# A change to a kernel

A Trainium2 kernel in Tile. Each change is traced through the code before it is run; then its result is given, and at the end why.

## The inputs

From the reference program:

~~~python
D_MODEL = 2048
BATCH = 1
SEQ = 256
DEPTH = 1
HEAD_DIM = 128
N_HEADS_A = 8
N_HEADS_B = 8
D_A = N_HEADS_A * HEAD_DIM
D_B = N_HEADS_B * HEAD_DIM
D_MIX = D_A + D_B
IDX_HEADS = 16
IDX_DIM = 64
DSA_TOPK_MAX = 256
MOBA_BLOCK = 256
MOBA_TOPK_MAX = 3
DSA_Q_CHUNK = 64
MOBA_Q_CHUNK = 16
RMS_EPS = 1e-6
NEG_INF = -1e30
COL_WIDTHS = [D_A, D_A, D_A, D_A,
              IDX_HEADS * IDX_DIM, IDX_DIM, IDX_HEADS,
              D_B, D_B, D_B, D_B]
D_IN = sum(COL_WIDTHS)
COL_SPLITS = [int(s) for s in np.cumsum(COL_WIDTHS)[:-1]]
kernel_name = "hybrid_dsa_moba_adaln_block"
_drawn_inputs = setup_inputs
def setup_inputs(seed: int = 0) -> dict:
    key = jax.random.key(seed)
    ks = jax.random.split(key, 12)
    nrm = jax.random.normal
    x = nrm(ks[0], (BATCH, SEQ, D_MODEL), jnp.float32)
    c = nrm(ks[1], (BATCH, D_MODEL), jnp.float32)
    w_ada = nrm(ks[2], (DEPTH, D_MODEL, 3 * D_MODEL), jnp.float32) * (0.5 * D_MODEL ** -0.5)
    b_ada = 0.01 * nrm(ks[3], (DEPTH, 3 * D_MODEL), jnp.float32)
    g_norm = 1.0 + 0.02 * nrm(ks[4], (DEPTH, D_MODEL), jnp.float32)
    w_in = nrm(ks[5], (DEPTH, D_MODEL, D_IN), jnp.float32) * D_MODEL ** -0.5
    q_norm_a = 1.0 + 0.02 * nrm(ks[6], (DEPTH, HEAD_DIM), jnp.float32)
    k_norm_a = 1.0 + 0.02 * nrm(ks[7], (DEPTH, HEAD_DIM), jnp.float32)
    k_norm_idx = 1.0 + 0.02 * nrm(ks[8], (DEPTH, IDX_DIM), jnp.float32)
    q_norm_b = 1.0 + 0.02 * nrm(ks[9], (DEPTH, HEAD_DIM), jnp.float32)
    k_norm_b = 1.0 + 0.02 * nrm(ks[10], (DEPTH, HEAD_DIM), jnp.float32)
    w_out = nrm(ks[11], (DEPTH, D_MIX, D_MODEL), jnp.float32) * D_MIX ** -0.5
    return {"x": x, "c": c, "w_ada": w_ada, "b_ada": b_ada, "g_norm": g_norm, "w_in": w_in,
            "q_norm_a": q_norm_a, "k_norm_a": k_norm_a, "k_norm_idx": k_norm_idx,
            "q_norm_b": q_norm_b, "k_norm_b": k_norm_b, "w_out": w_out}
def setup_inputs(seed=0):
    import zlib
    import numpy as np
    out = dict(_drawn_inputs(seed))
    spreads = {}
    factors = {'b_ada': 7.178,
     'g_norm': 5.366,
     'q_norm_a': 8.0,
     'k_norm_a': 8.0,
     'k_norm_idx': 7.349,
     'q_norm_b': 8.0,
     'k_norm_b': 8.0}
    for name, (base, spread) in spreads.items():
        noise = np.random.default_rng([zlib.crc32(name.encode()), seed]).standard_normal(out[name].shape)
        drawn = base * np.exp(spread * noise) if base else spread * noise
        out[name] = __import__('jax').numpy.asarray(drawn.astype(out[name].dtype))
    for name, factor in factors.items():
        out[name] = (out[name] * factor).astype(out[name].dtype)
    return out
~~~

## The kernel

This version passes the check below.

~~~python
from contextlib import ExitStack, contextmanager
import concourse.bass as bass
import concourse.tile as tile
from concourse import mybir
from concourse.masks import make_identity
from concourse._compat import with_exitstack
F32 = mybir.dt.float32
F32R = mybir.dt.float32r
AF = mybir.ActivationFunctionType
ALU = mybir.AluOpType
P = 128
L = 256
D = 2048
KT = D // P
DIN = 9296
HD = 128
EPS = 1e-6
BIG = 2.56e32
NEG = -1e30
DONE = -3e38
TOPK = 64
COLS = {
    "i0": (4096, 384), "i1": (4480, 384), "i2": (4864, 336),
    "qa0": (0, 512), "qa1": (512, 512), "ka0": (1024, 512), "ka1": (1536, 512),
    "va0": (2048, 512), "va1": (2560, 512), "za0": (3072, 512), "za1": (3584, 512),
    "qb0": (5200, 512), "qb1": (5712, 512), "kb0": (6224, 512), "kb1": (6736, 512),
    "vb0": (7248, 512), "vb1": (7760, 512), "zb0": (8272, 512), "zb1": (8784, 512),
}
QUADS = ["b0", "b1", "a0", "a1"]
FINAL = ["i2", "i0", "i1"] + [c + q for q in QUADS for c in "zqkv"]
ORDER = ([c + q for q in QUADS[1:] for c in "zqkv"] + ["i2", "i0", "i1"] + [c + QUADS[0] for c in "zqkv"])
EDGES = [0, 1] + list(range(2, KT + 1, 2))
CHUNKS = list(zip(EDGES, EDGES[1:]))
NC = len(CHUNKS)
ADA_AT, ADA_FIRST, ADA_GAP, ADA_LAG, GATE_AT, GATE_GAP = 4, 4, 5.5, 2, 150, 8
NO_WAIT = mybir.DependencyInfo(mybir.DependencyClass.NoSync, mybir.DependencyReason.DATA)
@with_exitstack
def hybrid_block(ctx: ExitStack, tc: tile.TileContext, x, cols, w_ada_t, w_in, w_out, out):
    nc = tc.nc
    consts = ctx.enter_context(tc.tile_pool(name="consts", bufs=1))
    hp = ctx.enter_context(tc.tile_pool(name="hp", bufs=27))
    up = ctx.enter_context(tc.tile_pool(name="up", bufs=37))
    rawp = ctx.enter_context(tc.tile_pool(name="rawp", bufs=4))
    wsp = ctx.enter_context(tc.tile_pool(name="wsp", bufs=4))
    work = ctx.enter_context(tc.tile_pool(name="work", bufs=2))
    psum = ctx.enter_context(tc.tile_pool(name="psum", bufs=1, space=bass.MemoryType.PSUM))
    def u_tile(name, dt=F32, shape=(P, 512)):
        return up.tile(list(shape), dt, tag="u", name=name)
    def h_tile(name, dt=F32):
        return hp.tile([P, L], dt, tag="h", name=name)
    def mm_tile(name):
        return psum.tile([P, 512], F32, tag="mm", bufs=4, name=name)
    def ps_tile(tag, name):
        return psum.tile([P, 512], F32, tag=tag, bufs=1, name=name)
    last_on = {}
    @contextmanager
    def in_order():
        traced = nc.cur_bb.bb.instructions
        n = len(traced)
        yield
        for ins in traced[n:]:
            if ins.engine in last_on:
                tc.add_manual_dep(ins, last_on[ins.engine].name, NO_WAIT, reason="in_order")
            last_on[ins.engine] = ins
    cc = consts.tile([P, 85], F32, name="cc")
    nc.sync.dma_start(cc, cols)
    ident = consts.tile([P, P], F32, name="ident")
    make_identity(nc, ident)
    mhalf = consts.tile([P, 8], F32, name="mhalf")
    nc.vector.memset(mhalf, -0.5)
    dist_i = work.tile([P, 384], mybir.dt.int32, name="dist_i", tag="at", bufs=4)
    nc.gpsimd.iota(dist_i[:, :P], pattern=[[-1, P]], base=0, channel_multiplier=1)
    nc.gpsimd.iota(dist_i[:, P:], pattern=[[-1, L]], base=P, channel_multiplier=1)
    dist = consts.tile([P, 384], F32, name="dist")
    nc.vector.tensor_copy(dist, dist_i)
    sc = consts.tile([P, 384], F32, name="sc")
    nc.gpsimd.memset(sc, 0.0)
    for lo, n, b in ((0, P, 0), (P, L, P)):
        for tl, fill in ((dist, BIG), (sc, NEG)):
            nc.gpsimd.affine_select(out=tl[:, lo:lo + n], in_=tl[:, lo:lo + n], pattern=[[-1, n]],
                                    compare_op=ALU.is_ge, fill=fill, base=b, channel_multiplier=1)
    dista = consts.tile([P, 384], F32, name="dista")
    c_col, bmod, gcol, bgate = cc[:, 0:16], cc[:, 16:48], cc[:, 48:64], cc[:, 69:85]
    kidx_col = cc[:, 68:69]
    s_col = consts.tile([P, 16], F32, name="s_col")
    tnh = consts.tile([P, 16], F32, name="tnh")
    nc.scalar.activation(tnh, c_col, AF.Tanh, scale=0.5)
    nc.vector.scalar_tensor_tensor(s_col, tnh, 1.0, c_col, op0=ALU.add, op1=ALU.mult)
    nc.vector.tensor_scalar(s_col, s_col, 0.5, None, op0=ALU.mult)
    s_row = consts.tile([P, D], F32, name="s_row")
    for n in range(4):
        pt = mm_tile(f"pts{n}")
        for k in range(4):
            nc.tensor.transpose(pt[:, k * P:(k + 1) * P], s_col[:, 4 * n + k:4 * n + k + 1].to_broadcast([P, P]),
                                ident)
        with in_order():
            nc.vector.tensor_copy(s_row[:, n * 512:(n + 1) * 512], pt)
    for k0, k1 in CHUNKS:
        one = bmod[:, k0 + k1:2 * k1]
        nc.gpsimd.tensor_scalar(one, one, 1.0, None, op0=ALU.add)
    gneg = {}
    for i, g in enumerate("ab"):
        gt = consts.tile([P, 1], F32, name=f"gneg{g}")
        nc.vector.scalar_tensor_tensor(gt, cc[:, 64 + 2 * i:65 + 2 * i], -(HD ** -0.5),
                                       cc[:, 65 + 2 * i:66 + 2 * i], op0=ALU.mult, op1=ALU.mult)
        gneg[g] = gt
    def rsqrt(dst, ssq, n):
        nc.gpsimd.tensor_scalar(dst, ssq, 1.0 / n, EPS, op0=ALU.mult, op1=ALU.add)
        nc.gpsimd.tensor_tensor(dst, dst, mhalf[:, :dst.shape[1]], op=ALU.pow)
    w_in_r = w_in.rearrange("(k p) n -> p k n", p=P)
    w_out_r = w_out.rearrange("(k p) n -> p k n", p=P)
    loads = []
    def ada_loads(c):
        ls = [dict(kind="ada", c=c, col=s * KT + k, to=("mod", c, s * (k1 - k0) + k - k0), h=(0, D))
              for k0, k1 in [CHUNKS[c]] for k in range(k0, k1) for s in range(2)]
        ls[-1]["end"] = c
        return ls
    def w_load(src, g, c0, w, kts, kset, first, last, start, final):
        return dict(kind="w", src=src, g=g, c0=c0, w=w, kts=kts, kset=kset, first=first, last=last,
                    start=start, final=final)
    loads += ada_loads(0)
    half = dict(loads[-1])
    loads[-1]["h"], half["h"], half["to"] = (0, D // 2), (D // 2, D), ("mod", 0, "half")
    del loads[-1]["end"]
    loads.append(half)
    ada = [ld for c in range(1, NC) for ld in ada_loads(c)]
    gates = [dict(kind="ada", col=2 * KT + j, to=("gate", j // 4, j % 4), h=(0, D)) for j in range(KT)]
    for n in range(4):
        gates[4 * n + 3]["end"] = NC + n
    known, ready = CHUNKS[0][1], []
    pos = {g: 0 for g in ORDER}
    n_kt, ada_at, gate_at = 0, ADA_AT, GATE_AT
    def between():
        nonlocal ada_at, gate_at
        if ada and n_kt >= ada_at:
            for _ in range(ADA_FIRST if ada_at == ADA_AT else 1):
                ld = ada.pop(0)
                loads.append(ld)
                if "end" in ld:
                    ready.append((n_kt + ADA_LAG, CHUNKS[ld["end"]][1]))
            ada_at += ADA_GAP
        elif gates and n_kt >= gate_at:
            loads.append(gates.pop(0))
            gate_at += GATE_GAP
    turn = list(ORDER)
    while turn:
        while ready and (ready[0][0] <= n_kt or known == pos[turn[0]]):
            known = ready.pop(0)[1]
            if known == KT:
                turn.sort(key=FINAL.index)
        g = turn.pop(0)
        c0, w = COLS[g]
        seg0, end = pos[g], known
        assert end > seg0
        gs = [c + g[1:] for c in "zqkv"]
        if g[0] == "z" and end == seg0 + 1 and [pos[o] for o in gs] == 4 * [seg0]:
            between()
            turn = [o for o in turn if o not in gs]
            members = [w_load(w_in_r, o, COLS[o][0], 512, [seg0], "h", True, True, seg0 == 0, end == KT)
                       for o in gs]
            loads.append(dict(kind="quad", quad=g[1:], k=seg0, members=members))
            n_kt += 4
            for o in gs:
                pos[o] = end
                if end < KT:
                    turn.append(o)
            continue
        for k in range(seg0, end, 4):
            n = min(4, end - k)
            between()
            loads.append(w_load(w_in_r, g, c0, w, list(range(k, k + n)), "h", k == seg0, k + n == end,
                                seg0 == 0, end == KT))
            n_kt += n * w / 512
        pos[g] = end
        if end < KT:
            turn.append(g)
    loads += gates
    yk = {"b0": range(8, 12), "b1": range(12, 16), "a0": range(0, 4), "a1": range(4, 8)}
    seq = [(0, QUADS[:3]), (1, QUADS[:3]), (0, QUADS[3:]), (1, QUADS[3:]), (2, QUADS), (3, QUADS)]
    for n, qs in seq:
        for q in qs:
            loads.append(w_load(w_out_r, f"o{n}", n * 512, 512, list(yk[q]), "y", q == QUADS[0],
                                q == QUADS[-1], True, True))
    n_start = 2 * CHUNKS[0][1] + 1
    loads.insert(n_start - 1, loads.pop(n_start))
    n_issued = 0
    late = []
    def issue(upto):
        nonlocal n_issued
        while n_issued < min(upto, len(loads)):
            ld = loads[n_issued]
            raw = rawp.tile([P, 2048], F32, tag="raw", name=f"raw{n_issued}")
            if ld["kind"] == "ada":
                h0, h1 = ld["h"]
                ld["v"] = raw[:, :h1 - h0]
                nc.sync.dma_start(ld["v"], w_ada_t[ld["col"] * P:(ld["col"] + 1) * P, h0:h1])
                while late:
                    nc.sync.dma_start(*late.pop(0))
            elif ld["kind"] == "quad":
                q, k = ld["quad"], ld["k"]
                base, off = 0 if q[0] == "a" else COLS["qb0"][0], 512 * int(q[1])
                v = raw.rearrange("p (c n) -> p c n", n=512)
                src = w_in[k * P:(k + 1) * P, base:base + 4096].rearrange("p (c n) -> p c n", n=1024)
                first_c = (COLS[ld["members"][0]["g"]][0] - base - off) // 1024
                if n_issued == n_start - 1:
                    nc.sync.dma_start(v[:, first_c:first_c + 1, :], src[:, first_c:first_c + 1, off:off + 512])
                    rest = [(lo, hi) for lo, hi in ((first_c + 1, 4), (0, first_c)) if hi > lo]
                    late.extend((v[:, lo:hi, :], src[:, lo:hi, off:off + 512]) for lo, hi in rest)
                else:
                    nc.sync.dma_start(v, src[:, :, off:off + 512])
                for m in ld["members"]:
                    c = (COLS[m["g"]][0] - base - off) // 1024
                    m["v"] = v[:, c:c + 1, :]
            else:
                kts, w = ld["kts"], ld["w"]
                v = raw[:, :len(kts) * w].rearrange("p (k n) -> p k n", n=w)
                nc.sync.dma_start(v, ld["src"][:, kts[0]:kts[-1] + 1, ld["c0"]:ld["c0"] + w])
                ld["v"] = v
            n_issued += 1
    mod = {}
    def gemv(ld):
        kind, c, i = ld["to"]
        if (kind, c) not in mod:
            mod[kind, c] = work.tile([P, 8], F32, name=f"m{kind}{c}", tag="m" + kind)
        i = 7 if i == "half" else i
        h0, h1 = ld["h"]
        nc.vector.tensor_tensor_reduce(out=ld["v"], in0=ld["v"], in1=s_row[:, h0:h1], scale=1.0, scalar=0.0,
                                       op0=ALU.mult, op1=ALU.add, accum_out=mod[kind, c][:, i:i + 1])
        if "end" in ld:
            ada_done.append(ld["end"])
    ada_done = []
    subs = []
    for li, ld in enumerate(loads):
        for m in ld.get("members", [ld] if ld["kind"] == "w" else []):
            n = len(m["kts"])
            parts = [(o, min(o + 2, n)) for o in range(0, n, 2)]
            for o, e in parts:
                subs.append(dict(li=li, ld=m, o=o, e=e, first=m["first"] and o == 0, last=m["last"] and e == n))
    next_load = 0
    def cast_hi(j):
        nonlocal next_load
        if j >= len(subs):
            return
        sb = subs[j]
        while next_load <= sb["li"]:
            issue(next_load + 4)
            if loads[next_load]["kind"] == "ada":
                gemv_todo.append(loads[next_load])
            next_load += 1
        flush_gemv()
        ld = sb["ld"]
        v = ld["v"][:, sb["o"]:sb["e"], :]
        n, w = v.shape[1], v.shape[2]
        hi = wsp.tile([P, 2, 512], F32R, tag="wh", name=f"wh{j}")
        nc.scalar.activation(hi[:, :n, :w], v, AF.Copy)
        sb["hi"] = hi
    def cast_lo(j):
        if j >= len(subs):
            return
        sb = subs[j]
        v = sb["ld"]["v"][:, sb["o"]:sb["e"], :]
        n, w = v.shape[1], v.shape[2]
        lo = wsp.tile([P, 2, 512], F32R, tag="wl", name=f"wl{j}")
        nc.vector.tensor_tensor(lo[:, :n, :w], v, sb["hi"][:, :n, :w].bitcast(F32), op=ALU.subtract)
        sb["lo"] = lo
    gemv_todo = []
    def flush_gemv():
        while gemv_todo:
            gemv(gemv_todo.pop(0))
    issue(1)
    xt = []
    for t in range(2):
        for j in range(4):
            xx = u_tile(f"x_{t}_{j}")
            nc.sync.dma_start(xx, x[t * P:(t + 1) * P, j * 512:(j + 1) * 512])
            xt.append(xx)
    ssx = consts.tile([P, 8], F32, name="ssx")
    rx = consts.tile([P, 2], F32, name="rx")
    def x_norm(t):
        for j in range(4):
            junk = work.tile([P, 512], F32, name=f"junkx{t}{j}", tag="big", bufs=2)
            with in_order():
                nc.scalar.activation(junk, xt[4 * t + j], AF.Square, accum_out=ssx[:, 4 * t + j:4 * t + j + 1])
        r = rx[:, t:t + 1]
        with in_order():
            nc.vector.tensor_reduce(r, ssx[:, 4 * t:4 * t + 4], axis=mybir.AxisListType.X, op=ALU.add)
            rsqrt(r, r, D)
    def x_scale(j):
        for t in range(2):
            if j == 0 and t == 1:
                nc.gpsimd.tensor_scalar(xt[4 * t + j], xt[4 * t + j], rx[:, t:t + 1], 0.0, op0=ALU.mult, op1=ALU.add)
            else:
                nc.scalar.activation(xt[4 * t + j], xt[4 * t + j], AF.Copy, scale=rx[:, t:t + 1])
    xnT, ptx = {}, {}
    def x_transpose(k2):
        pt = ptx[k2] = ps_tile(("tr", "s", "pt", "pv")[k2 % 4], f"ptx{k2}")
        for t in range(2):
            for i in range(2):
                k = 2 * k2 + i
                nc.tensor.transpose(pt[:, i * L + t * P:i * L + (t + 1) * P],
                                    xt[4 * t + k // 4][:, (k % 4) * P:(k % 4 + 1) * P], ident)
    def x_gain(k):
        xnT[k] = h_tile(f"xnT{k}")
        nc.scalar.activation(xnT[k], ptx[k // 2][:, k % 2 * L:(k % 2 + 1) * L], AF.Copy, scale=gcol[:, k:k + 1])
    hhi, hlo = {}, {}
    def start_mod():
        m = 2 * CHUNKS[0][1] - 1
        ss = mod["mod", 0]
        nc.vector.tensor_tensor(ss[:, :m], ss[:, :m], bmod[:, :m], op=ALU.add)
    def build_h(b):
        k0, k1 = CHUNKS[b]
        n = k1 - k0
        ss = mod["mod", b]
        if b == 0:
            m = 2 * n - 1
            nc.vector.scalar_tensor_tensor(ss[:, m:m + 1], ss[:, 7:8], ss[:, m:m + 1], bmod[:, m:m + 1],
                                           op0=ALU.add, op1=ALU.add)
        else:
            nc.vector.tensor_tensor(ss[:, :2 * n], ss[:, :2 * n], bmod[:, 2 * k0:2 * k1], op=ALU.add)
        for i in range(n):
            k = k0 + i
            sh, am = ss[:, i:i + 1], ss[:, n + i:n + i + 1]
            hhi[k] = h_tile(f"hhi{k}", F32R)
            if b == 0:
                nc.scalar.activation(hhi[k], xnT[k], AF.Identity, bias=sh, scale=am)
                nc.vector.tensor_scalar(xnT[k], xnT[k], am, sh, op0=ALU.mult, op1=ALU.add)
            else:
                nc.scalar.activation(xnT[k], xnT[k], AF.Identity, bias=sh, scale=am)
                nc.scalar.activation(hhi[k], xnT[k], AF.Copy)
            hlo[k] = h_tile(f"hlo{k}", F32R)
            nc.vector.tensor_tensor(hlo[k], xnT[k], hhi[k].bitcast(F32), op=ALU.subtract)
        yield 0
    gate_bc = {}
    def build_gate(n):
        gz = mod["gate", n]
        nc.vector.tensor_tensor(gz[:, :4], gz[:, :4], bgate[:, 4 * n:4 * n + 4], op=ALU.add)
        pm = ps_tile("pv", f"pgate{n}")
        for k in range(4):
            nc.tensor.transpose(pm[:, k * P:(k + 1) * P], gz[:, k:k + 1].to_broadcast([P, P]), ident)
        gate_bc[n] = u_tile(f"gate{n}")
        nc.scalar.activation(gate_bc[n], pm, AF.Copy)
        yield 0
    proj = {}
    quad = {}
    yT = {}
    kiT = consts.tile([P, L], F32, name="kiT")
    w2 = consts.tile([P, 32], F32, name="w2")
    sm = consts.tile([P, 64], F32, name="sm")
    def idx_k():
        for t in range(2):
            src = proj["i2", t]
            junk = work.tile([P, P], F32, name=f"junki{t}", tag="junk")
            nc.scalar.activation(junk[:, :64], src[:, 256:320], AF.Square, accum_out=sm[:, t:t + 1])
            nc.vector.tensor_scalar(w2[:, 16 * t:16 * t + 16], src[:, 320:336], 2.0 ** -5, None, op0=ALU.mult)
        rsqrt(sm[:, 2:4], sm[:, 0:2], 64)
        yield 0
        kk = work.tile([P, 384], F32, name="kk", tag="at", bufs=4)
        for t in range(2):
            for j in range(2):
                nc.scalar.activation(kk[:, t * P + j * 64:t * P + j * 64 + 64], proj["i2", t][:, 256:320],
                                     AF.Copy, scale=sm[:, 2 + t:3 + t])
        yield 0
        pt = ps_tile("pt", "ptk")
        for t in range(2):
            nc.tensor.transpose(pt[:, t * P:(t + 1) * P], kk[:, t * P:(t + 1) * P], ident)
        nc.scalar.activation(kiT, pt[:, :L], AF.Copy, scale=kidx_col)
        yield 0
    def idx_pair(p):
        yield ("need", [f"i{p // 3}"])
        g, c = f"i{p // 3}", (p % 3) * P
        pt = ps_tile("tr", f"ptq{p}")
        for t in range(2):
            nc.tensor.transpose(pt[:, t * P:(t + 1) * P], proj[g, t][:, c:c + P], ident)
        qi = work.tile([P, L], F32, name=f"qi{p}", tag="qi")
        nc.scalar.activation(qi, pt[:, :L], AF.Copy)
        yield 0
        for j in range(2):
            h = 2 * p + j
            ps = ps_tile("s" if j == 0 else "pv", f"lg{h}")
            r0 = 64 * j
            nc.tensor.matmul(ps[:, :P], qi[r0:r0 + 64, :P], kiT[r0:r0 + 64, :P], start=True, stop=True)
            nc.tensor.matmul(ps[:, P:384], qi[r0:r0 + 64, P:], kiT[r0:r0 + 64, :], start=True, stop=True)
            rl = work.tile([P, 384], F32, name=f"rl{h}", tag="at", bufs=4)
            nc.scalar.activation(rl, ps[:, :384], AF.Relu)
            for t, lo, hi in ((0, 0, P), (1, P, 384)):
                nc.vector.scalar_tensor_tensor(sc[:, lo:hi], rl[:, lo:hi], w2[:, 16 * t + h:16 * t + h + 1],
                                               sc[:, lo:hi], op0=ALU.mult, op1=ALU.add)
        yield 0
    def idx_top():
        m8 = work.tile([P, 16], F32, name="m8", tag="m8")
        for r in range(TOPK // 8):
            for t, lo, hi in ((0, 0, P), (1, P, 384)):
                nc.vector.max(m8[:, 8 * t:8 * t + 8], sc[:, lo:hi])
            for t, lo, hi in ((0, 0, P), (1, P, 384)):
                nc.vector.match_replace(out=sc[:, lo:hi], in_to_replace=m8[:, 8 * t:8 * t + 8],
                                        in_values=sc[:, lo:hi], imm_value=DONE)
            yield 0
        nc.vector.tensor_scalar(dista, sc, DONE * 0.5, BIG, op0=ALU.is_ge, op1=ALU.mult)
        nc.vector.tensor_tensor(dista, dista, dist, op=ALU.add)
        yield 0
    def chain(*gs):
        for g in gs:
            yield from g
    def prep(q, c):
        ssq = quad.setdefault((q, c), work.tile([P, 16], F32, name=f"ss{c}{q}", tag="ss", bufs=3))
        for t in range(2):
            for h in range(4):
                junk = work.tile([P, P], F32, name=f"j{c}{q}{t}{h}", tag="junk")
                nc.scalar.activation(junk, proj[c + q, t][:, h * HD:(h + 1) * HD], AF.Square,
                                     accum_out=ssq[:, 4 * t + h:4 * t + h + 1])
        rsqrt(ssq[:, 8:16], ssq[:, 0:8], HD)
        yield 1
        for t in range(2):
            for h in range(4):
                s = proj[c + q, t][:, h * HD:(h + 1) * HD]
                nc.scalar.activation(s, s, AF.Copy, scale=ssq[:, 8 + 4 * t + h:9 + 4 * t + h])
        yield 0
    def prep_z(q):
        for t in range(2):
            z = proj["z" + q, t]
            th = work.tile([P, 512], F32, name=f"th{q}{t}", tag="big", bufs=2)
            nc.scalar.activation(th, z, AF.Tanh, scale=0.5)
            nc.vector.scalar_tensor_tensor(z, th, 1.0, z, op0=ALU.add, op1=ALU.mult)
            yield 0
    def head(q, h):
        hs = slice(h * HD, (h + 1) * HD)
        hid = int(q[1]) * 4 + h
        name = f"{q}{h}"
        pt = ps_tile("tr", "tr" + name)
        for i, c in enumerate("qk"):
            for t in range(2):
                nc.tensor.transpose(pt[:, i * L + t * P:i * L + (t + 1) * P], proj[c + q, t][:, hs], ident)
        qk = work.tile([P, 512], F32, name="qk" + name, tag="qk", bufs=2)
        nc.vector.tensor_copy(qk[:, :L], pt[:, :L])
        nc.scalar.activation(qk[:, L:], pt[:, L:], AF.Copy, scale=gneg[q[0]])
        nb = work.tile([P, 384], F32, name="nb" + name, tag="nb", bufs=2)
        nc.gpsimd.tensor_scalar(nb, dista if q[0] == "a" else dist, 2.0 ** -(hid + 1), 0.0,
                                op0=ALU.mult, op1=ALU.add)
        yield 1
        ps = ps_tile("s", "s" + name)
        nc.tensor.matmul(ps[:, :P], qk[:, :P], qk[:, L:L + P], start=True, stop=True)
        nc.tensor.matmul(ps[:, P:384], qk[:, P:L], qk[:, L:], start=True, stop=True)
        ns = work.tile([P, 384], F32, name="ns" + name, tag="at", bufs=4)
        st = work.tile([P, 8], F32, name="st" + name, tag="st", bufs=4)
        for t, lo, hi in ((0, 0, P), (1, P, 384)):
            nc.vector.tensor_tensor_reduce(out=ns[:, lo:hi], in0=ps[:, lo:hi], in1=nb[:, lo:hi], scale=1.0,
                                           scalar=3e38, op0=ALU.add, op1=ALU.min, accum_out=st[:, t:t + 1])
        for t, lo, hi in ((0, 0, P), (1, P, 384)):
            nc.scalar.activation(ns[:, lo:hi], ns[:, lo:hi], AF.Exp, bias=st[:, t:t + 1], scale=-1.0,
                                 accum_out=st[:, 2 + t:3 + t])
        yield 1
        yield ("need", ["prepz" + q, "v" + q])
        pp = ps_tile("pt", "pt" + name)
        for i in range(3):
            nc.tensor.transpose(pp[:, i * P:(i + 1) * P], ns[:, i * P:(i + 1) * P], ident)
        pT = work.tile([P, 384], F32, name="pT" + name, tag="pT", bufs=2)
        nc.scalar.activation(pT, pp[:, :384], AF.Copy)
        nc.vector.reciprocal(st[:, 4:6], st[:, 2:4])
        for t in range(2):
            z = proj["z" + q, t][:, hs]
            nc.vector.tensor_scalar(z, z, st[:, 4 + t:5 + t], None, op0=ALU.mult)
        yield 1
        pv = ps_tile("pv", "pv" + name)
        nc.tensor.matmul(pv[:, :L], proj["v" + q, 0][:, hs], pT[:, :L], start=True, stop=False,
                         skip_group_check=True)
        nc.tensor.matmul(pv[:, P:L], proj["v" + q, 1][:, hs], pT[:, L:], start=False, stop=True,
                         skip_group_check=True)
        for t in range(2):
            nc.tensor.transpose(pv[:, L + t * P:L + (t + 1) * P], proj["z" + q, t][:, hs], ident)
        yg = work.tile([P, 512], F32, name="yg" + name, tag="yg", bufs=1)
        nc.scalar.activation(yg[:, :L], pv[:, L:], AF.Copy, scale=0.5)
        nc.vector.tensor_tensor(yg[:, L:], pv[:, :L], yg[:, :L], op=ALU.mult)
        k = (0 if q[0] == "a" else 8) + hid
        y = u_tile(f"yT{k}", F32R, (P, 2, L))
        nc.scalar.activation(y[:, 0, :], yg[:, L:], AF.Copy)
        nc.vector.tensor_tensor(y[:, 1, :], yg[:, L:], y[:, 0, :].bitcast(F32), op=ALU.subtract)
        yT[k] = y
        yield 0
    class Bg:
        def __init__(self):
            self.tasks = []
            self.done = set()
            self.now = 0
        def add(self, gen, mark=None, after=()):
            self.tasks.append(dict(gen=gen, mark=mark, at=self.now, need=set(after)))
        def step(self, budget):
            self.now += 1
            for t in list(self.tasks):
                if budget <= 0:
                    break
                if t["at"] > self.now or not t["need"] <= self.done:
                    continue
                if self.advance(t):
                    budget -= 1
        def advance(self, t):
            try:
                r = next(t["gen"])
            except StopIteration:
                self.tasks.remove(t)
                if t["mark"]:
                    self.done.add(t["mark"])
                return False
            if isinstance(r, tuple):
                t["need"] = set(r[1])
                if t["need"] <= self.done:
                    return self.advance(t)
                return True
            t["at"] = self.now + 1 + r
            return True
        def drain(self, mark):
            while mark not in self.done:
                n = len(self.done)
                before = self.now
                self.now += 1
                for t in list(self.tasks):
                    if t["need"] <= self.done:
                        self.advance(t)
                        if mark in self.done:
                            break
                assert self.now - before < 1000
    bg_q = Bg()
    LA = 2
    def start_gemv(i):
        nonlocal next_load
        issue(i + 4)
        with in_order():
            gemv(loads[i])
        next_load = i + 1
    for i in range(n_start - 1):
        start_gemv(i)
        if i == 0:
            x_norm(0)
            x_norm(1)
            with in_order():
                x_scale(0)
                x_transpose(0)
    issue(n_start + 4)
    next_load = n_start
    with in_order():
        cast_hi(0)
        cast_lo(0)
        x_gain(0)
        start_mod()
        x_scale(1)
        for k in range(1, CHUNKS[0][1]):
            x_gain(k)
    start_gemv(n_start)
    with in_order():
        for k2 in range(1, 4):
            x_transpose(k2)
        for _ in build_h(0):
            pass
    ada_done.remove(0)
    with in_order():
        for j in range(1, LA):
            cast_hi(j)
            cast_lo(j)
        for k in range(CHUNKS[0][1], 4):
            x_gain(k)
        x_scale(2)
        x_scale(3)
    acc_ps = {}
    n_heads = 0
    started = set()
    def evac(ld):
        g, w = ld["g"], ld["w"]
        if ld["kset"] == "h":
            for t in range(2):
                ps = acc_ps.pop((g, t))
                if ld["start"]:
                    proj[g, t] = u_tile(f"p_{g}_{t}")
                    nc.scalar.activation(proj[g, t][:, :w], ps[:, :w], AF.Copy)
                else:
                    nc.vector.tensor_tensor(proj[g, t][:, :w], ps[:, :w], proj[g, t][:, :w], op=ALU.add)
        else:
            n = int(g[1])
            for t in range(2):
                ps = acc_ps.pop((g, t))
                o = xr[n, t]
                w = 256 if n == 3 and t == 1 else 512
                for c in range(0, 512, w):
                    tmp = work.tile([P, 512], F32, name=f"o{n}{t}{c}", tag="big", bufs=2)
                    nc.vector.tensor_tensor(tmp[:, :w], ps[:, c:c + w], gate_bc[n][:, c:c + w], op=ALU.mult)
                    nc.vector.tensor_tensor(o[:, c:c + w], tmp[:, :w], o[:, c:c + w], op=ALU.add)
                    nc.sync.dma_start(out[t * P:(t + 1) * P, n * 512 + c:n * 512 + c + w], o[:, c:c + w])
    xr = {}
    pend = []
    since = 99
    def start_heads(gap):
        nonlocal since
        since += 1
        live = len([1 for tk in bg_q.tasks if tk["mark"] and tk["mark"].startswith("hd")])
        if pend and live < 3 and since >= gap:
            q, h = pend[0]
            need = {"prepq" + q, "prepk" + q} | ({"top"} if q[0] == "a" else set())
            if need <= bg_q.done:
                pend.pop(0)
                bg_q.add(head(q, h), f"hd{q}{h}")
                since = 0
    def group_done(g):
        if g[0] == "i":
            bg_q.done.add(g)
        if g == "i2":
            bg_q.add(chain(idx_k(), *[idx_pair(p) for p in (6, 7, 0, 1, 2, 3, 4, 5)], idx_top()), "top")
        if g[0] in "qk" and g[1] in "ab":
            bg_q.add(prep(g[1:], g[0]), "prep" + g)
        if g[0] == "k" and g[1] in "ab":
            pend.extend((g[1:], h) for h in range(4))
        if g[0] == "v":
            bg_q.done.add(g)
        if g[0] == "z":
            bg_q.add(prep_z(g[1:]), "prepz" + g[1:])
    total = len(subs)
    for j in range(total):
        sb = subs[j]
        ld = sb["ld"]
        if 1 <= j <= 4:
            with in_order():
                x_transpose(3 + j)
                for k in range(3 * j + 1, 3 * j + 4):
                    x_gain(k)
        if ld["kset"] == "h":
            for c, (k0, k1) in enumerate(CHUNKS[1:], 1):
                if k0 <= ld["kts"][-1] and k0 not in hhi:
                    bg_q.drain(f"h{c}")
        if ld["kset"] == "y" and "xload" not in started:
            started.add("xload")
            for n in range(4):
                for t in range(2):
                    xr[n, t] = u_tile(f"xr{n}{t}")
                    nc.scalar.dma_start(xr[n, t], x[t * P:(t + 1) * P, n * 512:(n + 1) * 512])
        cast_hi(j + LA)
        cast_lo(j + LA)
        for c in ada_done:
            if c < NC:
                bg_q.add(build_h(c), f"h{c}")
            else:
                bg_q.add(build_gate(c - NC), f"gate{c - NC}")
        ada_done.clear()
        w = ld["w"]
        g = ld["g"]
        if sb["first"]:
            for t in range(2):
                acc_ps[g, t] = mm_tile(f"mm_{ld['kset']}{ld['kts'][0]}_{g}_{t}")
        if ld["kset"] == "y":
            for k in ld["kts"][sb["o"]:sb["e"]]:
                while k not in yT:
                    bg_q.now += 1
                    for tk in list(bg_q.tasks):
                        if tk["need"] <= bg_q.done:
                            bg_q.advance(tk)
                    start_heads(1)
        ks = list(enumerate(ld["kts"][sb["o"]:sb["e"]]))
        order = [(i, k, t) for t in range(2) for i, k in ks] if sb["last"] else [(i, k, t) for i, k in ks for t in range(2)]
        for i, k, t in order:
            ps = acc_ps[g, t][:, :w]
            ts_ = slice(t * P, (t + 1) * P)
            if ld["kset"] == "h":
                a_hi, a_lo = hhi[k][:, ts_], hlo[k][:, ts_]
            else:
                a_hi, a_lo = yT[k][:, 0, ts_], yT[k][:, 1, ts_]
            st = sb["first"] and i == 0
            en = sb["last"] and i == len(ks) - 1
            nc.tensor.matmul(ps, a_hi, sb["hi"][:, i, :w], start=st, stop=False)
            nc.tensor.matmul(ps, a_hi, sb["lo"][:, i, :w], start=False, stop=False)
            nc.tensor.matmul(ps, a_lo, sb["hi"][:, i, :w], start=False, stop=en)
        if sb["last"]:
            if ld["kset"] == "y":
                bg_q.drain(f"gate{ld['g'][1]}")
            evac(ld)
            if ld["kset"] == "h" and ld["final"]:
                group_done(g)
        start_heads(3)
        bg_q.step(9)
    assert not bg_q.tasks and not pend
def kernel(x, c, w_ada, b_ada, g_norm, w_in, q_norm_a, k_norm_a, k_norm_idx, q_norm_b, k_norm_b, w_out):
    import numpy as np
    import concourse.bacc as bacc
    from concourse.bass_utils import run_bass_kernel_spmd
    def col(a):
        return np.asarray(a).reshape(-1, P).T
    b = np.asarray(b_ada).reshape(3, D)
    bmod = np.concatenate([col(b[i])[:, k0:k1] for k0, k1 in CHUNKS for i in range(2)], axis=1)
    ki = np.asarray(k_norm_idx).reshape(64, 1)
    cols = np.ascontiguousarray(np.concatenate(
        [col(c), bmod, col(g_norm), col(q_norm_a), col(k_norm_a), col(q_norm_b),
         col(k_norm_b), np.concatenate([ki, ki], axis=0), col(b[2])], axis=1))
    arrays = {
        "in_x": np.ascontiguousarray(np.asarray(x).reshape(L, D)),
        "in_cols": cols,
        "in_w_ada_t": np.ascontiguousarray(np.asarray(w_ada).reshape(D, 3 * D).T),
        "in_w_in": np.ascontiguousarray(np.asarray(w_in).reshape(D, DIN)),
        "in_w_out": np.ascontiguousarray(np.asarray(w_out).reshape(D, D)),
    }
    nc = bacc.Bacc("TRN2", target_bir_lowering=False, num_devices=1)
    args = [nc.dram_tensor(n, a.shape, mybir.dt.from_np(a.dtype), kind="ExternalInput").ap()
            for n, a in arrays.items()]
    args.append(nc.dram_tensor("out_0", (L, D), F32, kind="ExternalOutput").ap())
    with tile.TileContext(nc) as tc:
        hybrid_block(tc, *args)
    r = run_bass_kernel_spmd(nc, [arrays], core_ids=[0])
    return r.results[0]["out_0"].reshape(1, L, D)
~~~

## The check

Each version is built for the chip and then run in the instruction-level simulator with its race detector on. The run must end, and the outputs must be finite and agree with the reference within bounds. A version can fail by a data race, a semaphore race, a deadlock, NaN or inf, wrong values, a read of memory that it has not written, or a refusal by the build. The simulator fills memory that was never written with NaN and refuses most reads of bytes that still belong to an earlier tile. Tile gives a tile its slot at its first write; tiles of one tag take their slots in the order in which the code first writes them, while other ready work may be reordered; a deadlock over slots is found when the kernel is built.

## Change 1, to the kernel above

~~~diff
--- before.py
+++ after.py
@@ -39,7 +39,7 @@
     nc = tc.nc
     consts = ctx.enter_context(tc.tile_pool(name="consts", bufs=1))
     hp = ctx.enter_context(tc.tile_pool(name="hp", bufs=27))
-    up = ctx.enter_context(tc.tile_pool(name="up", bufs=37))
+    up = ctx.enter_context(tc.tile_pool(name="up", bufs=30))
     rawp = ctx.enter_context(tc.tile_pool(name="rawp", bufs=4))
     wsp = ctx.enter_context(tc.tile_pool(name="wsp", bufs=4))
     work = ctx.enter_context(tc.tile_pool(name="work", bufs=2))
~~~

### Trace

1. One hunk. The `up` pool goes from `bufs=37` to `bufs=30`. Every tile of tag "u" is affected: `x_t_j`, `p_g_t`, `gate`, `yT`, `xr`, each 2 KiB per partition. No index, shape, PSUM bank or engine operand is altered. SBUF use falls by 14 KiB, so space is not at issue.

2. Who takes "u" slots, in code order? First come the eight `x_{t}_{j}` tiles. Then `evac` takes two for each group when `ld["start"]` holds: `proj[g, t] = u_tile(f"p_{g}_{t}")`. COLS has 19 groups, so that makes 38. After them come `yT` (16), `gate` (4) and `xr` (8). The `x` tiles are last read by `x_transpose(7)` at j = 4, and that work needs no further "u" tile, so those eight slots come back.

3. When does each group start? The turn loop is run by hand, with `known` = 1 at first.
   - n_kt 0: quad b1, k 0.
   - n_kt 4: four ada loads are taken (ready at 6 with known 2), then quad a0, k 0.
   - n_kt 8: known 2. za1, qa1, ka1, va1 take k 0..1, reaching 16.
   - i2 and i0 take k 0..1, reaching 18.8. Known becomes 4, and i1 takes k 0..3, reaching 21.8.
   - zb0, qb0, kb0, vb0 take k 0..3, reaching 37.8.

   All 19 groups have therefore started by n_kt 38.

4. When does any group finish? After the first four, one ada load is taken per 5.5 units. The second round runs b1 1→4 for z and 1→6 for the rest, a0 1→6 up to 1→8, a1 2→8 up to 2→10, i2 and i0 2→12, i1 4→12, zb0 and qb0 4→14. The last chunk is loaded near n_kt 148 and known becomes 16 near 150. Only then does `turn.sort(key=FINAL.index)` put i2 first. `group_done` needs `ld["final"]`, so no reader of `proj` in `idx_k`, `prep` or `head` exists before that point. Each started `proj` tile stays live because a later `evac` reads and writes it: `nc.vector.tensor_tensor(proj[g, t][:, :w], ps[:, :w], proj[g, t][:, :w], op=ALU.add)`.

5. That gives 38 live tiles, yet the passing code has 37 slots. How does it fit? The 38th is vb0, t = 1. Its evacuating activation waits while the sum stays in one of the four "mm" PSUM slots (`bufs=4`). Three slots remain for the later groups. At the sort vb0 stands behind i2, i0 and i1, so its next segment is not due before them. Once i2 is final, `idx_k` reads it and needs no "u" tile, so its slots free and vb0 proceeds. The count agrees with 37.

6. The same with 30. b1, a0 and a1 take 24 slots; i2, i0 and i1 take 6. That makes 30, all full. zb0 t 0 and t 1 find no slot, so their two sums keep two "mm" banks. qb0 t 0 and t 1 keep the other two. kb0 now calls `acc_ps[g, t] = mm_tile(...)`, and its first write is `nc.tensor.matmul(ps, a_hi, sb["hi"]..., start=st, stop=False)`. That needs a fifth "mm" slot.

7. Can reordering free something? A "u" slot frees only after the last access of b1, a0, a1 or an index group. Each of those still has segments to add, and every segment needs new "mm" tiles. Tiles of tag "mm" are first written in code order, so those tiles stand behind kb0's. The earlier `pts` tiles of that tag are copied to `s_row` and long gone. The wait closes on itself: kb0's bank waits for the zb0 or qb0 evacuation, which waits for a "u" slot, which waits for second-round matmuls, which wait for kb0's bank.

8. Could the four-slot PSUM count be larger? The other tags "tr", "s", "pt" and "pv" have one bank each and make up the eight banks. The Trainium skill on PSUM gives eight 2 KiB banks per partition, and a [128, 512] F32 accumulator fills one. No other tag can serve kb0.

9. Weighing: the cycle depends on slot counts and fixed first-write order alone, so it holds on every schedule. Later pressure from `yT`, `gate` and `xr` is never reached. No unordered access or unwritten read arises before it. The forecast is a slot deadlock found at build.

Verdict before the run: it deadlocks (chance of passing: 3 in 100).

### Result

The version deadlocked.

~~~text
DeadlockException: Deadlock detected!
Tile nbb02_2860 (needed by I-2861, InstTensorScalarPtr from kernel.py::437) is waiting for a slot of tag 'nb' of pool 'work' (bufs=2); all of that tag's slots are held by nbb00_2657, nbb01_2759.
Tile p_zb0_0_698 (needed by I-699, InstActivation from kernel.py::572) is waiting for a slot of tag 'u' of pool 'up' (bufs=30); all of that tag's slots are held by p_i0_0_614, p_i0_1_616, p_i1_0_658, p_i1_1_660, p_i2_0_592, p_i2_1_594, p_ka0_0_437, p_ka0_1_439, p_ka1_0_533, p_ka1_1_535, p_kb1_0_343, p_kb1_1_345, p_qa0_0_419, p_qa0_1_421, p_qa1_0_506, p_qa1_1_508, p_qb1_0_300, p_qb1_1_302, p_va0_0_458, p_va0_1_460, p_va1_0_568, p_va1_1_570, p_vb1_0_376, p_vb1_1_378, p_za0_0_403, p_za0_1_405, p_za1_0_482, p_za1_1_484, p_zb1_0_273, p_zb1_1_275.
Tile mm_h0_kb0_0_754 (needed by I-756, InstMatmult from kernel.py::664) is waiting for a slot of tag 'mm' of pool 'psum' (bufs=4); all of that tag's slots are held by mm_h0_qb0_0_711, mm_h0_qb0_1_712, mm_h0_zb0_0_668, mm_h0_zb0_1_669.
Tile wh24_793 (needed by I-794, InstActivation from kernel.py::255) is waiting for a slot of tag 'wh' of pool 'wsp' (bufs=4); all of that tag's slots are held by wh20_707, wh21_725, wh22_750, wh23_768.
Tile raw31_874 (needed by I-875, InstDMACopy from kernel.py::196) is waiting for a slot of tag 'raw' of pool 'rawp' (bufs=4); all of that tag's slots are held by raw26_745, raw27_747, raw29_790, raw30_842.
If the tiles on a line above must be live at the same time, raise bufs= for their tag or give some of them another tag.
  line 699, in kernel: with tile.TileContext(nc) as tc:
~~~

## Why change 1 failed

Another version passed the same check. Against the failing version (the hunks that bear on the fault; 8 others are left out):

~~~diff
--- before.py
+++ after.py
@@ -33,13 +33,14 @@
 CHUNKS = list(zip(EDGES, EDGES[1:]))
 NC = len(CHUNKS)
 ADA_AT, ADA_FIRST, ADA_GAP, ADA_LAG, GATE_AT, GATE_GAP = 4, 4, 5.5, 2, 150, 8
+SYNC = mybir.DependencyInfo(mybir.DependencyClass.Sync, mybir.DependencyReason.DATA)
 NO_WAIT = mybir.DependencyInfo(mybir.DependencyClass.NoSync, mybir.DependencyReason.DATA)
 @with_exitstack
 def hybrid_block(ctx: ExitStack, tc: tile.TileContext, x, cols, w_ada_t, w_in, w_out, out):
     nc = tc.nc
     consts = ctx.enter_context(tc.tile_pool(name="consts", bufs=1))
     hp = ctx.enter_context(tc.tile_pool(name="hp", bufs=27))
-    up = ctx.enter_context(tc.tile_pool(name="up", bufs=30))
+    up = ctx.enter_context(tc.tile_pool(name="up", bufs=37))
     rawp = ctx.enter_context(tc.tile_pool(name="rawp", bufs=4))
     wsp = ctx.enter_context(tc.tile_pool(name="wsp", bufs=4))
     work = ctx.enter_context(tc.tile_pool(name="work", bufs=2))
~~~

The message shows the cycle. In pool `up` with `bufs=30`, all 30 slots are held by the two `p_` tiles each of b1, a0, a1 (12 groups) and of i0, i1, i2: 15 groups, 30 tiles. `p_zb0_0` waits for a slot, so its evacuation `nc.scalar.activation(proj[g, t][:, :w], ps[:, :w], AF.Copy)` cannot run and zb0's two PSUM sums stay in "mm". qb0's two sums fill the rest of `bufs=4`. `mm_h0_kb0_0` therefore has no bank.

The 30 slots can free only after later segments are added with `proj[g, t][:, :w], op=ALU.add`, since `group_done` needs `ld["final"]`. Those segments need "mm" tiles first written after kb0's, and tiles of one tag are first written in code order, a stated rule of the check. The waits close. The lines on "wh" and "raw" likely follow from the stalled matmuls, and the one on "nb" from heads that cannot proceed.

All 19 groups start before any finishes, so 38 tiles want slots. The same loops stand in the passing kernel, where 37 slots leave only `p_vb0_1` waiting and one "mm" bank held, so three banks serve the later segments. The repair's `bufs=37` restores that and cures the cycle.

On a chip. The build stops while the instructions are being ordered, so no program exists and nothing reaches a chip.

The trace in hindsight. The forecast was right. Steps 6 and 7 decided it, and the message names the same tiles: `p_zb0_0` waiting on "u", `mm_h0_kb0_0` behind zb0's and qb0's four sums. The schedule in steps 3 and 4 recounts correctly, including the sort near 150.

Step 5 is false in one reason: "Once i2 is final, `idx_k` reads it and needs no "u" tile, so its slots free". `idx_pair(6)` and `idx_pair(7)` also read `proj[g, t]` for i2, because `p // 3` is 2, so the slots free only after those. They need no "u" tile either, so the conclusion stands.

The doubt in step 8, whether another tag could serve kb0, is settled by the message's "mm" line.

To carry over. When a change cuts `bufs` of a tag whose tiles are written in an early pass and read back in later ones, count all tiles live before the first can finish, then count the PSUM banks that the unevacuated sums would hold.
